# A change to a kernel

A Trainium2 kernel in raw Bass. Each change is traced through the code before it is run; then its result is given, and at the end why.

## The inputs

From the reference program:

~~~python
D_MODEL = 1024
BATCH = 1
SEQ = 256
DEPTH = 1
GRID_W = 64
CTX_LEN = 256
N_HEADS = 6
QK_NOPE_DIM = 128
QK_ROPE_DIM = 64
V_HEAD_DIM = 128
Q_LORA_RANK = 384
KV_LORA_RANK = 256
MLA_WIDTH = N_HEADS * V_HEAD_DIM
FOURIER_GROUPS = 4
FOURIER_GROUP_DIM = 64
FOURIER_WIDTH = FOURIER_GROUPS * FOURIER_GROUP_DIM
MIX_WIDTH = MLA_WIDTH + FOURIER_WIDTH
IN_PROJ_WIDTH = FOURIER_WIDTH + Q_LORA_RANK + KV_LORA_RANK + QK_ROPE_DIM
ROPE_BASE = 10000.0
Q_BLOCK = 128
N_EXPERTS = 32
TOP_K = 4
D_FF = 1024
SWIGLU_LIMIT = 7.0
SWIGLU_ALPHA = 1.702
EXPERT_BLOCK = 128
RMS_EPS = 1e-6
N_MOD = 6
DEPTH_2 = 2
HEAD_DIM = 64
MOBA_HEADS = D_MODEL // (2 * HEAD_DIM)
MOBA_BLOCK = 256
MOBA_TOPK = 3
NSA_HEADS = D_MODEL // (2 * HEAD_DIM)
NSA_KV_GROUPS = 2
NSA_HEADS_PER_GROUP = NSA_HEADS // NSA_KV_GROUPS
NSA_CMP_BLOCK = 32
NSA_CMP_STRIDE = 16
NSA_CMP_HIDDEN = 256
NSA_SLC_BLOCK = 64
NSA_TOPN = 16
NSA_WINDOW = 512
NSA_FORCE_SCORE = 1e6
FOX_HEADS = D_MODEL // HEAD_DIM
NEG_INF = -1e30
def setup_inputs(seed=0):
    out = dict(first_inputs(seed))
    for name, value in second_inputs(seed + 1).items():
        if name != "x":
            out[name + "_2"] = value
    return out
def setup_inputs(seed=0):
    import zlib
    import numpy as np
    out = dict(_drawn_inputs(seed))
    spreads = {}
    factors = {'norm_ffn_post': 3.228,
     'norm_q_lat': 7.241,
     'norm_kv_lat': 2.799,
     'b_router': 2.773,
     'b_gate': 8.0,
     'b_up': 8.0,
     'b_down': 8.0,
     'mix_norm_2': 5.627,
     'cmp_pos_k_2': 8.0,
     'final_norm_2': 2.869}
    for name, (base, spread) in spreads.items():
        noise = np.random.default_rng([zlib.crc32(name.encode()), seed]).standard_normal(out[name].shape)
        drawn = base * np.exp(spread * noise) if base else spread * noise
        out[name] = __import__('jax').numpy.asarray(drawn.astype(out[name].dtype))
    for name, factor in factors.items():
        out[name] = (out[name] * factor).astype(out[name].dtype)
    return out
~~~

## The kernel

This version passes the check below. Parts that the changes do not touch are left out, as marked.

~~~python
import math
from contextlib import ExitStack
import numpy as np
import concourse.bass as bass
import concourse.mybir as mybir
F32 = mybir.dt.float32
I32 = mybir.dt.int32
U32 = mybir.dt.uint32
ALU = mybir.AluOpType
ACT = mybir.ActivationFunctionType
AX = mybir.AxisListType.X
P = 128
# ... lines 13 to 34 left out
BUCKETS = 32
# ... lines 36 to 51 left out
LASTING = CONST["swap"][0]
def shape_constants():
    out = np.zeros((P, NCONST), np.float32)
    buckets = np.zeros((BUCKETS, 2, 512), np.float32)
# ... lines 56 to 74 left out
    strict = (n[:, None] < n[None, :]).astype(np.float32).reshape(QT, P, SEQ).transpose(1, 0, 2)
    put("tri", incl)
    put("stri", strict)
    half = ROPE // 2
    inv = (1.0 / (np.float32(10000.0) ** (np.arange(0, half, 2, dtype=np.float32) / np.float32(half)))).astype(np.float32)
    row = (n // 64).astype(np.float32)
    col = (n % 64).astype(np.float32)
    a = np.concatenate([row[:, None] * inv, col[:, None] * inv], axis=-1)
    put("cos", np.tile(np.repeat(np.cos(a).T, 2, axis=0), (2, 1)))
    put("sin", np.tile(np.repeat(np.sin(a).T, 2, axis=0), (2, 1)))
    big = 2 * np.pi * (np.outer(n, n) % SEQ) / SEQ
    norm = 1.0 / math.sqrt(SEQ * HD)
    put("ncos", (np.cos(big) * norm).reshape(QT, P, SEQ).transpose(1, 0, 2))
    put("nsin", (-np.sin(big) * norm).reshape(QT, P, SEQ).transpose(1, 0, 2))
    put("iota", np.tile(np.arange(P), (P, 1)))
    nf = np.maximum(n, 1).astype(np.float32)
    large = 16 + (np.log(nf / np.float32(16)) / np.float32(math.log(64)) * np.float32(16)).astype(np.int32)
    bucket = np.where(n < 16, n, np.minimum(large, BUCKETS - 1))
    fwd = np.zeros((BUCKETS, 512))
    fwd[bucket, n + 256] = 1.0
    buckets[:, 0] = fwd[:, ::-1]
    buckets[:, 1] = np.where(np.arange(512) <= 255, 0.0, NEG)
    q = n[:, None]
    put("causal", np.where(n[None, :] <= q, 0.0, NEG).reshape(QT, P, SEQ).transpose(1, 0, 2))
    end = np.arange(NCMP) * CMP_STRIDE + CMP_BLOCK - 1
    seen = end[None, :] <= q
    put("cmpvalid", seen.any(1).astype(np.float32).reshape(QT, P).T)
    put("twin", (np.arange(P)[:, None] % HD == np.arange(HD)[None, :]).astype(np.float32))
    put("heads16", (np.arange(P)[:, None] // 16 == np.arange(8)[None, :]).astype(np.float32))
    e = np.arange(EXPERTS)
    put("etri", (e[:, None] < e[None, :]).astype(np.float32))
    return out, buckets
def bcast_row(ap, n):
    return bass.AP(ap.tensor, ap.offset, [[0, P], [1, n]])
def stack(ap, p=P):
    return ap.rearrange("(c p) n -> p c n", p=p)
class Memory:
    def __init__(self, nc):
        self.nc = nc
        self.stack = ExitStack()
        self.of_stage, self.of_last = [], []
    def sb(self, name, shape, dt=F32):
        return self.stack.enter_context(self.nc.sbuf_tensor(name, shape, dt))
    def lasting(self, name):
        return self.stack.enter_context(self.nc.semaphore(name))
    def sem(self, name):
        context = self.nc.semaphore(name)
        s = context.__enter__()
        self.of_stage.append((context, s))
        return s
    def clear_last(self, pool):
        for _, s in self.of_last:
            pool.sem_clear(s)
    def end_stage(self):
        for context, _ in self.of_last:
            context.__exit__(None, None, None)
        self.of_stage, self.of_last = [], self.of_stage
def cst(m, name, rows=P, lo=0, n=None):
    at, width = CONST[name]
    src = m.consts
    if at >= LASTING:
        src, at = m.early, at - LASTING
    return src[0:rows, at + lo:at + (width if n is None else lo + n)]
def col(m, name, i=0, n=1):
    at, _ = ROWS[name]
    return m.cols[:, at + i:at + i + n]
def spread(ap, n):
    return ap.rearrange("p (a b) -> p a b", b=1).to_broadcast([ap.shape[0], ap.shape[1], n])
def stage_input(nc, m, t):
    s = m.stage = Memory(nc)
    rows = s.sb("rows", [P, P])
    ctx_sb = s.sb("ctx_sb", [P, QT, D])
    xn = m.hT[:].rearrange("p c n -> p (c n)").rearrange("p (i n) -> p i n", i=QT)
    hcT = s.sb("hcT", [P, C, SEQ])
    junk = s.sb("junk", [P, D])
    sums = s.sb("sums", [P, 16])
    std = s.sb("std", [P, 16])
    rstd = s.sb("rstd", [P, 16])
    silu = s.sb("silu32", [P, C, 32])
    mods = s.sb("mods", [P, 512])
# ... lines 155 to 161 stand in the diff
    late_in = m.sem("late_in")
    consts_in, rows_in, x_in, ctx_in, tab_in = (m.sem(n) for n in ("consts_in", "rows_in", "x_in", "ctx_in", "tab_in"))
    moda_in = [m.sem(f"moda_in{c}") for c in range(C)]
    win_in = [m.sem("win_in0"), m.sem("win_in1")]
    m.up_in = m.lasting("up_in")
    m.modb_in = [m.lasting(f"modb_in{c}") for c in range(4)]
    squares, stds, rstds, normed = (m.sem(n) for n in ("squares", "stds", "rstds", "normed"))
    rows_t, cols_ready, silu_ready, xt_ps, ctx_ps, moda_ps = (
        m.sem(n) for n in ("rows_t", "cols_ready", "silu_ready", "xt_ps", "ctx_ps", "moda_ps"))
    silu_zero, mods_ps, mods_sb = m.sem("silu_zero"), m.sem("mods_ps"), m.sem("mods_sb")
    modv_ready, gain_ready, hT_ready, hcT_ready = (m.sem(n) for n in ("modv_ready", "gain_ready", "hT_ready", "hcT_ready"))
    line_ps, line_ready = m.sem("line_ps"), m.sem("line_ready")
    proj_ps, lat_raw, rope_raw, lat_sq, lat_std, lat_rstd, lat_normed, lat_tps, lat_ready = (
        m.sem(n) for n in ("proj_ps", "lat_raw", "rope_raw", "lat_sq", "lat_std", "lat_rstd", "lat_normed", "lat_tps", "lat_ready"))
    m.toeplitz_out = m.lasting("toeplitz_out")
    ps = m.ps
    win = m.ring[:, 16:24, :]
    with nc.Block() as block:
        @block.gpsimd
        def _(pool):
            m.clear_last(pool)
            pool.memset(silu[:], 0.0).then_inc(silu_zero, 1)
        @block.sync
        def _(sp):
            early = 2 * P
            sp.dma_start(m.consts[:, 0:early], t["consts"][:, 0:early]).then_inc(consts_in, 16)
            sp.dma_start(tab[:], t["rel_bias_2"]).then_inc(tab_in, 16)
            sp.dma_start(buckets[:], t["buckets"]).then_inc(tab_in, 16)
            for name, src in (("pre", t["norm_attn_pre"]), ("mix", t["mix_norm_2"]), ("mlp", t["mlp_norm_2"]),
                              ("qlat", t["norm_q_lat"]), ("kvlat", t["norm_kv_lat"]), ("c", t["c"]),
                              ("cctx", t["c_ctx"]), ("bmod", t["b_mod"])):
                at, n = ROWS[name]
                flat = bass.AP(src.tensor, 0, [[P, n], [1, P]])
                sp.dma_start(rows[at:at + n, :], flat).then_inc(rows_in, 16)
            sp.dma_start(m.x[:], stack(t["x"][0])).then_inc(x_in, 16)
            sp.dma_start(ctx_sb[:], stack(t["ctx"][0])).then_inc(ctx_in, 16)
            for c in range(C):
                sp.dma_start(m.ring[:, 2 * c:2 * c + 2, :].rearrange("p a n -> p (a n)"),
                             t["w_mod"][0, c * P:(c + 1) * P, 0:2 * D]).then_inc(moda_in[c], 16)
            for i in range(2):
                src = stack(t["w_in"][0, 512 * i:512 * i + 512, :])
                sp.dma_start(win[:, 4 * i:4 * i + 4, 0:IN_W], src).then_inc(win_in[i], 16)
# ... lines 204 to 212 stand in the diff
                sp.dma_start(m.wqr[:, k, :].rearrange("p (h n) -> p h n", h=HEADS), src[:, :, NOPE:]).then_inc(m.up_in, 16)
            sp.dma_start(m.wkv[:], stack(t["w_kv_up"][0])).then_inc(m.up_in, 16)
            sp.wait_ge(mods_ps, 1)
            for c in range(4):
                sp.dma_start(m.ring[:, 4 * c:4 * c + 4, :].rearrange("p a n -> p (a n)"),
                             t["w_mod"][0, c * P:(c + 1) * P, 2 * D:]).then_inc(m.modb_in[c], 16)
            sp.wait_ge(late_in, 32)
        @block.scalar
        def _(act):
            def rms(src, i):
                act.activation(junk[:, 0:src.shape[1]], src, ACT.Square, accum_out=sums[:, i:i + 1]).then_inc(squares, 1)
            act.wait_ge(x_in, 16)
            for i in range(QT):
                if i:
                    act.wait_ge(squares, i)
                rms(m.x[:, i, :], i)
            act.wait_ge(ctx_in, 16)
            for i in range(QT):
                act.wait_ge(squares, QT + i)
                rms(ctx_sb[:, i, :], QT + i)
            act.wait_ge(squares, 4)
            act.wait_ge(m.init, 1)
            act.activation(std[:, 0:4], sums[:, 0:4], ACT.Sqrt, scale=1.0 / D, bias=m.eps[:, 0:1]).then_inc(stds, 1)
            act.wait_ge(cols_ready, 1)
            at = ROWS["c"][0]
            act.activation(m.silu[:].rearrange("p c s -> p s c"),
                           m.cols[:, at:at + 16].rearrange("p (s c) -> p s c", s=2), ACT.Silu).then_inc(silu_ready, 1)
            act.wait_ge(silu_ready, 1)
            act.wait_ge(silu_zero, 1)
# ... lines 242 to 247 stand in the diff
                act.activation(hcT[:, c, :], ps[:, 4 + c // 2, (c % 2) * SEQ:(c % 2 + 1) * SEQ], ACT.Identity,
                               bias=modv[:, c, 1:2], scale=gain[:, c, 1:2]).then_inc(hcT_ready, 1)
            act.wait_ge(proj_ps, 1)
            act.copy(qlat[:], ps[:, 0:2, 0:QLAT]).then_inc(lat_raw, 1)
            act.wait_ge(proj_ps, 2)
            act.copy(kvlat[:].rearrange("p a n -> p (a n)"), ps[:, 2:4, :].rearrange("p a n -> p (a n)")).then_inc(lat_raw, 1)
            act.wait_ge(lat_raw, 2)
            for i in range(QT):
                if i:
                    act.wait_ge(lat_sq, i)
                act.activation(junk[:, 0:QLAT], qlat[:, i, :], ACT.Square, accum_out=sums[:, 4 + i:5 + i]).then_inc(lat_sq, 1)
            for i in range(2 * QT):
                act.wait_ge(lat_sq, QT + i)
                act.activation(junk[:, 0:KVLAT], kvlat[:, i, :], ACT.Square, accum_out=sums[:, 6 + i:7 + i]).then_inc(lat_sq, 1)
            act.wait_ge(lat_sq, 6)
            act.activation(std[:, 4:6], sums[:, 4:6], ACT.Sqrt, scale=1.0 / QLAT, bias=m.eps[:, 0:1]).then_inc(lat_std, 1)
            act.activation(std[:, 6:10], sums[:, 6:10], ACT.Sqrt, scale=1.0 / KVLAT, bias=m.eps[:, 0:1]).then_inc(lat_std, 1)
            act.wait_ge(lat_tps, 1)
            for k in range(3):
                act.activation(m.qlatT[:, k, :], ps[:, k // 2, (k % 2) * SEQ:(k % 2 + 1) * SEQ], ACT.Copy,
                               scale=col(m, "qlat", k)).then_inc(lat_ready, 1)
            act.wait_ge(lat_tps, 2)
            for k in range(2):
                act.activation(m.kvlatT[:, k, :], ps[:, 2 + k, :], ACT.Copy, scale=col(m, "kvlat", k)).then_inc(lat_ready, 1)
        @block.vector
        def _(v):
            v.memset(m.eps[:, 0:1], EPS)
            v.memset(m.eps[:, 1:2], EPS2).then_inc(m.init, 1)
            v.wait_ge(rows_t, 1)
            v.tensor_copy(m.cols[:], ps[:, 7, 0:NROWS]).then_inc(cols_ready, 1)
            v.wait_ge(stds, 1)
            v.reciprocal(rstd[:, 0:4], std[:, 0:4]).then_inc(rstds, 1)
            v.wait_ge(rstds, 1)
            for i in range(QT):
                v.tensor_scalar(xn[:, i, :], m.x[:, i, :], rstd[:, i:i + 1], None, ALU.mult).then_inc(normed, 1)
            for i in range(QT):
# ... lines 284 to 290 stand in the diff
                v.tensor_tensor(modv[:, b:16:4, :], ps[:, 7, b * P:(b + 1) * P].rearrange("p (j s) -> p j s", j=4)[:, :, 0:2],
                                spread(col(m, "bmod", 0, 16)[:, b:16:4], 2), ALU.add).then_inc(modv_ready, 1)
            v.wait_ge(modv_ready, 4)
            v.scalar_tensor_tensor(gain[:], modv[:, 8:16, :], 1.0, spread(col(m, "pre", 0, 8), 2), ALU.add, ALU.mult).then_inc(gain_ready, 1)
            v.wait_ge(gain_ready, 1)
            v.wait_ge(xt_ps, 1)
            for c in range(C):
                v.tensor_scalar(m.hT[:, c, :], ps[:, c // 2, (c % 2) * SEQ:(c % 2 + 1) * SEQ], gain[:, c, 0:1],
                                modv[:, c, 0:1], ALU.mult, ALU.add).then_inc(hT_ready, 1)
            v.wait_ge(proj_ps, 3)
            v.tensor_copy(m.kropeT[:], ps[:, 4, :]).then_inc(rope_raw, 1)
            v.wait_ge(proj_ps, 4)
            v.tensor_copy(m.uT[:].rearrange("p a n -> p (a n)"), ps[:, 5, :]).then_inc(rope_raw, 1)
            v.wait_ge(lat_std, 2)
            v.reciprocal(rstd[:, 4:10], std[:, 4:10]).then_inc(lat_rstd, 1)
            v.wait_ge(lat_rstd, 1)
            for i in range(QT):
                v.tensor_scalar(qlat[:, i, :], qlat[:, i, :], rstd[:, 4 + i:5 + i], None, ALU.mult).then_inc(lat_normed, 1)
            for i in range(2 * QT):
                v.tensor_scalar(kvlat[:, i, :], kvlat[:, i, :], rstd[:, 6 + i:7 + i], None, ALU.mult).then_inc(lat_normed, 1)
        @block.tensor
        def _(pe):
            ident = cst(m, "ident")
            pe.wait_ge(consts_in, 16)
            pe.wait_ge(rows_in, 16 * len(ROWS))
            pe.transpose(ps[:, 7, 0:NROWS], rows[0:NROWS, :], ident[0:NROWS, 0:NROWS]).then_inc(rows_t, 1)
            pe.wait_ge(tab_in, 32)
            pe.matmul(ps[0:16, 6, :], tab[:], buckets[:, 0, :], start=True, stop=True).then_inc(line_ps, 1)
            pe.wait_ge(normed, QT)
            for c in range(C):
                for i in range(QT):
                    mm = pe.transpose(ps[:, c // 2, (c % 2) * SEQ + i * P:(c % 2) * SEQ + (i + 1) * P],
                                      xn[:, i, c * P:(c + 1) * P], ident)
            mm.then_inc(xt_ps, 1)
            pe.wait_ge(silu_ready, 2)
            for c in range(C):
                pe.wait_ge(moda_in[c], 16)
                for j in range(4):
                    mm = pe.matmul(ps[32 * j:32 * (j + 1), 5, :], silu[:, c, :],
                                   m.ring[:, 2 * c + j // 2, (j % 2) * 512:(j % 2 + 1) * 512], start=(c == 0), stop=(c == C - 1))
            mm.then_inc(mods_ps, 1)
            pe.wait_ge(mods_sb, 1)
            pe.wait_ge(cols_ready, 1)
            for b in range(4):
                mm = pe.transpose(ps[:, 7, b * P:(b + 1) * P], mods[:, b * P:(b + 1) * P], ident)
            mm.then_inc(moda_ps, 1)
            pe.wait_ge(modv_ready, 4)
            pe.wait_ge(line_ready, 1)
            pe.wait_ge(normed, 2 * QT)
            for c in range(C):
                for i in range(QT):
                    mm = pe.transpose(ps[:, 4 + c // 2, (c % 2) * SEQ + i * P:(c % 2) * SEQ + (i + 1) * P],
                                      ctx_sb[:, i, c * P:(c + 1) * P], ident)
            mm.then_inc(ctx_ps, 1)
            pe.wait_ge(hT_ready, C)
            for i in range(2):
                pe.wait_ge(win_in[i], 32)
            for i in range(QT):
                for c in range(C):
                    mm = pe.matmul(ps[:, i, 0:QLAT], m.hT[:, c, i * P:(i + 1) * P], win[:, c, FOUR:FOUR + QLAT],
                                   start=(c == 0), stop=(c == C - 1))
            mm.then_inc(proj_ps, 1)
            for i in range(2 * QT):
                if i == QT:
                    pe.wait_ge(hcT_ready, C)
                src = m.hT if i < QT else hcT
                for c in range(C):
                    mm = pe.matmul(ps[:, 2 + i // 2, (i % 2) * KVLAT:(i % 2 + 1) * KVLAT], src[:, c, (i % 2) * P:(i % 2 + 1) * P],
                                   win[:, c, FOUR + QLAT:FOUR + QLAT + KVLAT], start=(c == 0), stop=(c == C - 1))
            mm.then_inc(proj_ps, 1)
            for j, src in enumerate((m.hT, hcT)):
                for c in range(C):
                    mm = pe.matmul(ps[:, 4, j * SEQ:(j + 1) * SEQ], win[:, c, D - P:D], src[:, c, :], start=(c == 0), stop=(c == C - 1))
            mm.then_inc(proj_ps, 1)
            for j in range(2):
                for c in range(C):
                    mm = pe.matmul(ps[:, 5, j * SEQ:(j + 1) * SEQ], win[:, c, j * P:(j + 1) * P], m.hT[:, c, :],
                                   start=(c == 0), stop=(c == C - 1))
            mm.then_inc(proj_ps, 1)
            pe.wait_ge(lat_raw, 2)
# ... lines 371 to 385 left out
def stage_latent(nc, m, t):
# ... lines 387 to 400 left out
    ps = m.ps
# ... lines 402 to 415 left out
    with nc.Block() as block:
# ... lines 417 to 570 left out
        def _(v):
            cos, sin = cst(m, "cos"), cst(m, "sin")
            three = lambda a: a.rearrange("p (b n) -> p b n", b=1).to_broadcast([P, 3, SEQ])
# ... lines 574 to 577 left out
            v.tensor_tensor(m.kropeT[:, 0:SEQ], m.kropeT[:, 0:SEQ], turn[:, 768:1024], ALU.add).then_inc(rope_done, 1)
# ... lines 579 to 585 left out
            v.tensor_tensor(qrope[0:ROPE, 0:HEADS:2, :], qropeT[0:ROPE], mul[0:ROPE], ALU.add)
            v.tensor_tensor(qrope[ROPE:P, 1:HEADS:2, :], qropeT[ROPE:P], mul[ROPE:P], ALU.add).then_inc(rope_done, 1)
            def modulate(c):
# ... lines 589 to 594 left out
                v.scalar_tensor_tensor(acc, m.ring[:, a:a + 4, :].rearrange("p a n -> p (a n)"), m.silu[:, c, 0:1], acc,
                                       ALU.mult, ALU.add).then_inc(modb_done, 1)
# ... lines 597 to 632 left out
def stage_residual(nc, m, t):
# ... lines 634 to 640 left out
    ps = m.ps
    rows = m.ring[:, 20:24, :].rearrange("p a n -> p (a n)")
    r_post, r_ffn, r_fpost = (m.ring[:, j, :] for j in range(3))
    junk = m.ring[:, 4, :]
    sum_ps, sum_sb, mix_ps, mix_sq, mix_std, mix_inv, row_mul, mixed, added = (
        m.sem(n) for n in ("sum_ps", "sum_sb", "mix_ps", "mix_sq", "mix_std", "mix_inv", "row_mul", "mixed", "added"))
    x_sq, x_std, x_inv, h2_mul, h2_ready, h2_ps, h2T_ready = (
        m.sem(n) for n in ("x_sq", "x_std", "x_inv", "h2_mul", "h2_ready", "h2_ps", "h2T_ready"))
    with nc.Block() as block:
        @block.gpsimd
        def _(pool):
            m.clear_last(pool)
        @block.sync
        def _(sp):
            sp.dma_start(m.wr[:], stack(t["w_router"][0])).then_inc(m.router_in, 16)
            sp.dma_start(m.br[:], t["b_router"]).then_inc(m.router_in, 16)
            sp.wait_ge(mix_ps, 2)
            load_expert0(sp, m, t, (3, 4))
        @block.tensor
        def _(pe):
            ident, ones = cst(m, "ident"), cst(m, "ones")
            for j in range(4):
                pe.matmul(ps[:, 4 + j, :], ones, rows[:, 512 * j:512 * (j + 1)], start=True, stop=True).then_inc(sum_ps, 1)
            for i in range(2):
                pe.wait_ge(m.wout_in[i], 16)
            for i in range(QT):
                for half in range(2):
                    for c in range(C):
                        mm = pe.matmul(ps[:, 2 * i + half, :], m.hT[:, c, i * P:(i + 1) * P], m.ring[:, 12 + c, half * 512:(half + 1) * 512],
                                       start=(c == 0), stop=(c == C - 1))
                mm.then_inc(mix_ps, 1)
            for j in range(4):
                pe.wait_ge(sum_sb, j + 1)
                pe.matmul(ps[:, 4 + j, :], ones, rows[:, 2048 + 512 * j:2048 + 512 * (j + 1)], start=True, stop=True).then_inc(sum_ps, 1)
            pe.wait_ge(added, 2)
            for i in range(QT):
                pe.wait_ge(h2_ready, i + 1)
                if i == 0:
                    pe.wait_ge(sum_sb, 8)
                for c in range(C):
                    mm = pe.transpose(ps[:, 4 * i + c // 4, (c % 4) * P:(c % 4 + 1) * P], h2[:, i, c * P:(c + 1) * P], ident)
                mm.then_inc(h2_ps, 1)
        @block.scalar
        def _(act):
            for j in range(8):
                act.wait_ge(sum_ps, j + 1)
                act.copy(rows[:, 512 * j:512 * (j + 1)], ps[:, 4 + j % 4, :]).then_inc(sum_sb, 1)
                if j == 3:
                    for i in range(QT):
                        act.wait_ge(mix_ps, i + 1)
                        if i:
                            act.wait_ge(mix_sq, i)
                        act.activation(junk, ps[:, 2 * i:2 * i + 2, :].rearrange("p a n -> p (a n)"), ACT.Square,
                                       accum_out=stats[:, i:i + 1]).then_inc(mix_sq, 1)
                    act.wait_ge(mix_sq, 2)
                    act.activation(stats[:, 2:4], stats[:, 0:2], ACT.Sqrt, scale=1.0 / D, bias=m.eps[:, 0:1]).then_inc(mix_std, 1)
            for i in range(QT):
                act.wait_ge(added, i + 1)
                act.wait_ge(mix_sq, 2)
                if i:
                    act.wait_ge(x_sq, i)
                act.activation(junk, m.x[:, i, :], ACT.Square, accum_out=stats[:, 4 + i:5 + i]).then_inc(x_sq, 1)
            act.wait_ge(x_sq, 2)
            act.activation(stats[:, 6:8], stats[:, 4:6], ACT.Sqrt, scale=1.0 / D, bias=m.eps[:, 0:1]).then_inc(x_std, 1)
            for i in range(QT):
                act.wait_ge(h2_ps, i + 1)
                act.copy(m.hT[:, 0:4, i * P:(i + 1) * P], ps[:, 4 * i, :].rearrange("p (c n) -> p c n", c=4)).then_inc(h2T_ready, 1)
                act.copy(m.hT[:, 4:8, i * P:(i + 1) * P], ps[:, 4 * i + 1, :].rearrange("p (c n) -> p c n", c=4)).then_inc(h2T_ready, 1)
        @block.vector
        def _(v):
            v.wait_ge(m.rowvec_in, 48)
            v.wait_ge(sum_sb, 2)
            v.tensor_tensor(r_post, r_post, rows[:, 0:D], ALU.mult).then_inc(row_mul, 1)
            v.wait_ge(mix_std, 1)
            v.reciprocal(stats[:, 2:4], stats[:, 2:4]).then_inc(mix_inv, 1)
            v.wait_ge(mix_inv, 1)
            v.wait_ge(row_mul, 1)
            for i in range(QT):
                v.scalar_tensor_tensor(h2[:, i, :], ps[:, 2 * i:2 * i + 2, :].rearrange("p a n -> p (a n)"), stats[:, 2 + i:3 + i],
                                       r_post, ALU.mult, ALU.mult).then_inc(mixed, 1)
                v.wait_ge(mixed, i + 1)
# ... lines 722 to 727 stand in the diff
            v.wait_ge(x_inv, 1)
            v.wait_ge(row_mul, 3)
            v.wait_ge(added, 2)
            for i in range(QT):
                v.scalar_tensor_tensor(h2[:, i, :], m.x[:, i, :], stats[:, 6 + i:7 + i], r_ffn, ALU.mult, ALU.mult).then_inc(h2_mul, 1)
                v.wait_ge(h2_mul, i + 1)
                v.tensor_tensor(h2[:, i, :], h2[:, i, :], rows[:, D:2 * D], ALU.add).then_inc(h2_ready, 1)
def stage_route(nc, m, t):
    s = m.moe
    m.keys = s.sb("keys", [P, QT, PASSES])
    m.gates = s.sb("gates", [P, QT, PASSES])
    m.brows = s.sb("brows", [3 * EXPERTS, D])
    m.pick = s.sb("pick", [3 * EXPERTS, PASSES])
    m.table = s.sb("table", [1, PASSES + 1 + EXPERTS], I32)
    r = Memory(nc)
    wr, br = m.wr, m.br
    logit = r.sb("logit", [P, QT, EXPERTS])
    best = r.sb("best", [P, QT, 8])
    index = r.sb("index", [P, QT, 8], U32)
    indexf = r.sb("indexf", [P, QT, 8])
    mask = r.sb("mask", [P, QT, EXPERTS])
    gate = r.sb("gate", [P, QT, EXPERTS])
    gsum = r.sb("gsum", [P, 2 * QT])
    key = r.sb("key", [P, QT, EXPERTS])
    keyT = r.sb("keyT", [EXPERTS, QT, P])
    gateT = r.sb("gateT", [EXPERTS, QT, P])
    more = r.sb("more", [EXPERTS, 4])
    tmp = r.sb("tmp", [EXPERTS, 3, PASSES])
    pick = m.pick[0:EXPERTS, :]
    base = r.sb("base", [EXPERTS, PASSES])
    ps = m.ps
    logit_ps, logit_sb, top8, top_i, top_f, picked, peak, exped = (
        m.sem(n) for n in ("logit_ps", "logit_sb", "top8", "top_i", "top_f", "picked", "peak", "exped"))
    g_chain, rank_ps, key_ok, more_chain, more_ps, table_ok, turned_ps, turned_sb, spread_ps, spread_sb = (
        m.sem(n) for n in ("g_chain", "rank_ps", "key_ok", "more_chain", "more_ps", "table_ok", "turned_ps", "turned_sb",
                           "spread_ps", "spread_sb"))
    m.brows_in = m.lasting("brows_in")
    with nc.Block() as block:
        @block.gpsimd
        def _(pool):
            m.clear_last(pool)
        @block.sync
        def _(sp):
            load_expert0(sp, m, t, (0, 1, 5))
            for j, name in enumerate(("b_gate", "b_up", "b_down")):
                sp.dma_start(m.brows[EXPERTS * j:EXPERTS * (j + 1), :], t[name][0]).then_inc(m.brows_in, 16)
        @block.tensor
        def _(pe):
            ident, ones = cst(m, "ident"), cst(m, "ones")
            pe.wait_ge(m.router_in, 32)
            for i in range(QT):
                for c in range(C):
                    pe.matmul(ps[:, 0, i * EXPERTS:(i + 1) * EXPERTS], m.hT[:, c, i * P:(i + 1) * P], wr[:, c, :], start=(c == 0), stop=False)
                mm = pe.matmul(ps[:, 0, i * EXPERTS:(i + 1) * EXPERTS], ones[0:1, :], br[:], start=False, stop=True)
            mm.then_inc(logit_ps, 1)
            pe.wait_ge(picked, 8)
            for i in range(QT):
                for j in range(QT):
                    pe.matmul(ps[:, 1, i * EXPERTS:(i + 1) * EXPERTS], cst(m, "stri", P, j * SEQ + i * P, P), mask[:, j, :],
                              start=(j == 0), stop=(j == QT - 1))
            for j in range(QT):
                pe.matmul(ps[0:EXPERTS, 2, 0:1], mask[:, j, :], ones[:, 0:1], start=(j == 0), stop=(j == QT - 1))
            pe.matmul(ps[0:EXPERTS, 2, 1:2], cst(m, "etri", EXPERTS), ones[0:EXPERTS, 0:1], start=True, stop=True).then_inc(rank_ps, 1)
            pe.wait_ge(more_chain, 5)
            pe.matmul(ps[0:EXPERTS, 2, 2:3], cst(m, "etri", EXPERTS), more[:, 1:2], start=True, stop=True)
            pe.matmul(ps[0:1, 3, PASSES:PASSES + 1], more[:, 1:2], ones[0:EXPERTS, 0:1], start=True, stop=True)
            pe.matmul(ps[0:1, 3, PASSES + 1:PASSES + 1 + EXPERTS], more[:, 1:2], cst(m, "etri", EXPERTS), start=True, stop=True).then_inc(more_ps, 1)
            pe.wait_ge(key_ok, 1)
            pe.wait_ge(g_chain, 5)
            for i in range(QT):
                pe.transpose(ps[0:EXPERTS, 4, i * P:(i + 1) * P], key[:, i, :], ident)
                mm = pe.transpose(ps[0:EXPERTS, 4, (2 + i) * P:(3 + i) * P], gate[:, i, :], ident)
            mm.then_inc(turned_ps, 1)
            pe.wait_ge(more_chain, 9)
            pe.matmul(ps[0:1, 3, 0:PASSES], more[:, 3:4], pick, start=True, stop=True).then_inc(more_ps, 1)
            pe.wait_ge(turned_sb, 2)
            pe.wait_ge(more_chain, 10)
            for i in range(QT):
                pe.matmul(ps[:, 5, i * PASSES:(i + 1) * PASSES], keyT[:, i, :], pick, start=True, stop=False)
                pe.matmul(ps[:, 5, i * PASSES:(i + 1) * PASSES], ones[0:EXPERTS, :], base[:], start=False, stop=True)
# ... lines 808 to 819 left out
        def _(v):
# ... lines 821 to 833 left out
            for k in range(TOPK):
                for i in range(QT):
                    if k == 0:
                        v.tensor_scalar(mask[:, i, :], iota[:, 0:EXPERTS], indexf[:, i, 0:1], None, ALU.is_equal).then_inc(picked, 1)
                    else:
                        v.wait_ge(picked, QT * k)
                        v.scalar_tensor_tensor(mask[:, i, :], iota[:, 0:EXPERTS], indexf[:, i, k:k + 1], mask[:, i, :],
                                               ALU.is_equal, ALU.add).then_inc(picked, 1)
# ... lines 842 to 845 left out
            v.tensor_reduce(gsum[:, QT:2 * QT], gate[:], AX, ALU.add).then_inc(g_chain, 1)
# ... lines 847 to 855 left out
            v.tensor_scalar(more[:, 1:2], more[:, 0:1], float(SLOTS), 1.0, ALU.is_gt, ALU.add).then_inc(more_chain, 1)
            for n in range(2, SEQ // SLOTS):
                v.wait_ge(more_chain, n)
                v.scalar_tensor_tensor(more[:, 1:2], more[:, 0:1], float(n * SLOTS), more[:, 1:2], ALU.is_gt, ALU.add).then_inc(more_chain, 1)
            v.wait_ge(more_chain, SEQ // SLOTS)
            v.sem_inc(more_chain, 1)
            v.scalar_tensor_tensor(key[:].rearrange("p i n -> p (i n)"), ps[:, 1, 0:QT * EXPERTS], 1.0,
                                   mask[:].rearrange("p i n -> p (i n)"), ALU.add, ALU.mult).then_inc(table_ok, 1)
            v.wait_ge(table_ok, 1)
            v.tensor_scalar(key[:], key[:], -1.0, None, ALU.add).then_inc(key_ok, 1)
# ... lines 866 to 879 left out
            v.tensor_scalar(m.table[:, PASSES + 1:], ps[0:1, 3, PASSES + 1:PASSES + 1 + EXPERTS], -1.0, None, ALU.add).then_inc(table_ok, 1)
# ... lines 881 to 884 left out
def expert_rows(t, e, k):
# ... lines 886 to 889 left out
    return w[0, bass.ds(e, 1), k * 512:(k + 1) * 512, :].rearrange("e (p a) n -> p (e a) n", p=P)
def stage_experts(nc, m, t):
    s = m.moe
    h2, ps = m.h2, m.ps
# ... lines 894 to 920 left out
    with nc.Block() as block:
# ... lines 922 to 925 left out
        def _(sp):
            with sp.Fori(1, EXPERTS) as e:
                last = sp.value_load(m.table[0:1, bass.ds(e + (PASSES + 1), 1)], min_val=0, max_val=EXPERTS + SPARE)
# ... lines 929 to 935 left out
            src = stack(t["even_w_in_2"][0])
# ... lines 937 to 939 left out
            sp.dma_start(columns(0)[:, :, 0:384], src[:, :, KC:KC + 384]).then_inc(m.even_in[0], 16)
            sp.dma_start(columns(0)[:, :, 384:512], src[:, :, KWN:KWN + P]).then_inc(m.even_in[0], 16)
            sp.dma_start(columns(4), src[:, :, NQ:NQ + 512]).then_inc(m.even_in[1], 16)
            sp.wait_ge(xt_ps, n + 1)
            sp.dma_start(columns(8), src[:, :, MQ:MQ + 512]).then_inc(m.even_in[2], 16)
            sp.dma_start(columns(12), src[:, :, MK:MK + 512]).then_inc(m.even_in[3], 16)
        @block.tensor
        def _(pe):
# ... lines 948 to 993 left out
            with pe.Fori(0, n) as i:
                landed = pe.value_load(m.table[0:1, bass.ds(i, 1)], min_val=0, max_val=EXPERTS - 1) * 16 + 16
# ... lines 996 to 1033 left out
        def _(act):
            n = passes(act)
            zero = cst(m, "iota", P, 0, 1).to_broadcast([P, 512])
# ... lines 1037 to 1062 left out
        def _(v):
            n = passes(v)
            iota = cst(m, "iota", P, 0, SLOTS)
            twice = iota.rearrange("p (a n) -> p a n", a=1).to_broadcast([P, 2, SLOTS])
# ... lines 1067 to 1069 left out
            v.tensor_copy(now[0:2 * EXPERTS, :], m.pick[0:2 * EXPERTS, 0:1].to_broadcast([2 * EXPERTS, SLOTS])).then_inc(now_ok, 1)
            with v.Fori(0, n) as i:
                v.wait_ge(x_ps, i + 1)
                for j in range(QT):
                    ins = v.tensor_scalar(sel[:, j, :], iota, m.keys[:, j, bass.ds(i + 1, 1)], None, ALU.is_equal)
                ins.then_inc(sel_ok, 1)
                v.wait_ge(selt_ps, i)
                for j in range(QT):
                    ins = v.tensor_scalar(selg[:, j, :, :], twice, m.keys[:, j, bass.ds(i, 1)], m.gates[:, j, bass.ds(i, 1)],
# ... lines 1079 to 1081 left out
                v.tensor_copy(now[0:2 * EXPERTS, :], m.pick[0:2 * EXPERTS, bass.ds(i + 1, 1)].to_broadcast([2 * EXPERTS, SLOTS]))
                v.tensor_copy(now[2 * EXPERTS:, :], m.pick[2 * EXPERTS:, bass.ds(i, 1)].to_broadcast([EXPERTS, SLOTS])).then_inc(now_ok, 1)
# ... lines 1084 to 1089 left out
                v.scalar_tensor_tensor(u[:], u[:], 1.0, g[:], ALU.add, ALU.mult).then_inc(act_mul, 1)
# ... lines 1091 to 1096 left out
            for i in range(QT):
                v.scalar_tensor_tensor(yg[:, i, :], total(i), stats[:, 2 + i:3 + i], m.r_g2[:], ALU.mult, ALU.mult).then_inc(ymul, 1)
                v.wait_ge(ymul, i + 1)
                v.tensor_tensor(m.x[:, i, :], m.x[:, i, :], yg[:, i, :], ALU.add).then_inc(x2_done, 1)
# ... lines 1101 to 1108 left out
        S = self.banks(u)[0]
# ... lines 1110 to 1113 left out
        S = self.banks(u)[0]
# ... lines 1115 to 1185 left out
class Turnover:
# ... lines 1187 to 1199 left out
    def collect(self, v, k):
# ... lines 1201 to 1203 left out
        v.tensor_tensor(self.acc, self.acc, self.sq[:, k % 2, :], ALU.add).then_inc(self.acc_ok, 1)
    def vector(self, v, scale=None, tmp=None):
        for k in range(4):
            src = self.m.ps[:, self.banks[k], :]
            v.wait_ge(self.pair_ps, 4 * self.n + k + 1)
            if scale is not None:
                twice = scale.rearrange("p (a n) -> p a n", a=1).to_broadcast([P, 2, SEQ])
                v.tensor_tensor(tmp[:, k % 2, :].rearrange("p (a n) -> p a n", a=2), src.rearrange("p (a n) -> p a n", a=2), twice,
                                ALU.mult).then_inc(self.scaled, 1)
                v.wait_ge(self.scaled, k + 1)
                src = tmp[:, k % 2, :]
            v.tensor_tensor(self.pair(k), self.pair(k), src, ALU.add).then_inc(self.x_ok, 1)
# ... lines 1216 to 1218 left out
def stage_second(nc, m, t):
    s = Memory(nc)
    mixT = m.x[:].rearrange("p i n -> p (i n)").rearrange("p (c n) -> p c n", c=C)
    hT, ps, ring = m.hT, m.ps, m.ring
# ... lines 1223 to 1263 left out
    blocks = m.r_g2[:].rearrange("p (j k n) -> p j k n", j=2, k=16)
# ... lines 1265 to 1303 left out
        m.sem(f"c_{n}") for n in ("ps", "bias", "peak", "sub", "exp", "sum", "inv", "gated", "ready", "pt", "taken"))
# ... lines 1305 to 1319 left out
    with nc.Block() as block:
# ... lines 1321 to 1328 left out
        def _(sp):
            src = stack(t["even_w_in_2"][0])
            for a, lo, n in ((0, VSL, 128), (128, VWN, 128), (256, GZ, 24)):
                sp.dma_start(wv[:, :, a:a + n], src[:, :, lo:lo + n]).then_inc(wv_in, 16)
            sp.wait_ge(m.toeplitz_out, 16)
            def toeplitz(dst, h, n, done):
                for i in range(QT):
                    rows = bass.AP(t["toeplitz"].tensor, h * P * 512 + SEQ - 1 - P * i, [[510, P], [P * 512, n], [1, (i + 1) * P]])
                    sp.dma_start(dst[:, :, i * P:i * P + (i + 1) * P], rows).then_inc(done, 16)
            toeplitz(toe_n, 8, 6, toe_n_in)
            toeplitz(toe(14), 14, 2, toe_n_in)
            with nc.allow_non_contiguous_dma(reason="small columns"):
                for j, name in enumerate(("cmp_pos_k_2", "cmp_pos_v_2")):
                    flat = bass.AP(t[name].tensor, 0, [[1, P], [P, 16]])
# ... lines 1343 to 1349 left out
            sp.dma_start(w_mv, src[:, :, MV:MV + 512]).then_inc(mv_in, 16)
            sp.wait_ge(proj_ps, 1 + ORDER.index("nq3"))
            toeplitz(toe_m, 0, 8, toe_m_in)
# ... lines 1353 to 1362 left out
            def mlp(layer):
                with sp.Fori(1, GROUPS // 2) as i:
                    for b in range(2):
                        sp.wait_ge(up_ps, i * 2 + (GROUPS * layer + b - 1))
                        sp.dma_start(mlp_w1[b], W1[layer][:, :, bass.ds(i * 1024 + b * 512, 512)]).then_inc(w1_in[b], 16)
                        sp.wait_ge(down_ps, i * 2 + (DOWNS * layer + b - 1))
                        sp.dma_start(mlp_w2[b], W2[layer][bass.ds(i * 2 + b, 1)].rearrange("g p c n -> p (g c) n")).then_inc(w2_in[b], 16)
# ... lines 1370 to 1401 left out
        def _(pe):
# ... lines 1403 to 1662 left out
            def scores_f(u):
# ... lines 1664 to 1668 left out
                attn.scores(pe, 12 + u, fqT[:, u, :], fkT[:, u, :], lambda hd: (
                    cst(m, "ident", P, HD * hd + u, 1)[HD * hd:HD * (hd + 1), :].to_broadcast([HD, P]), ncumT[HD * hd:HD * (hd + 1), :]))
# ... lines 1671 to 1769 left out
        def _(act):
# ... lines 1771 to 1808 left out
            for h in range(2):
                again = ps[:, b, 64 * h + 32:64 * h + 64].rearrange("p (g a n) -> p g a n", g=2, a=1).to_broadcast([P, 2, 4, 16])
# ... lines 1811 to 1908 left out
        def _(v):
# ... lines 1910 to 1945 left out
            def biased(u, h):
# ... lines 1947 to 1949 left out
                for i in range(QT):
                    ins = v.tensor_tensor(attn.part(u, i), attn.raw(u, i), toe(h)[:, :, i * P:i * P + (i + 1) * P], ALU.add)
# ... lines 1952 to 1961 left out
            v.tensor_scalar(gates[:], gates[:], 1.0, None, ALU.add).then_inc(gates_ok, 1)
# ... lines 1963 to 1978 left out
            for j, src in enumerate((kcT, vcT)):
                for g in range(2):
                    for half in range(2):
                        tok = src[:, g, 16 * half:16 * half + 240].rearrange("p (n k) -> p k n", k=16)[:, 0:16:2, :]
                        v.tensor_tensor(blocks[:, j, 8 * half:8 * half + 8, g * 16:g * 16 + NCMP], tok,
                                        spread(pos[:, j, 8 * half:8 * half + 8], NCMP), ALU.add).then_inc(blocks_ok, 1)
# ... lines 1985 to 1998 left out
            v.tensor_tensor(vbd, vrep[:].rearrange("p (a n) -> p a n", a=1).to_broadcast([P, 8, HD]), spread(cst(m, "heads16"), HD),
# ... lines 2000 to 2003 left out
            for i in range(QT):
# ... lines 2005 to 2009 left out
                v.tensor_tensor(out[:, :, 0:3, :], raw[:, :, 0:3, :], toe_n.rearrange("p (q h) n -> p h q n", h=2)[:, :, :, late], ALU.add)
                v.tensor_tensor(out[:, :, 3, :], raw[:, :, 3, :], toe(14)[:, :, late], ALU.add).then_inc(c_bias, 1)
# ... lines 2012 to 2017 left out
            v.tensor_reduce(ctop[:, 1, :], probC[:].rearrange("p (h n) -> p h n", n=16), AX, ALU.add).then_inc(c_sum, 1)
# ... lines 2019 to 2037 left out
            for j in range(2):
# ... lines 2039 to 2041 left out
                v.tensor_tensor(out, out, ps[:, b, :], ALU.add).then_inc(got_v, 1)
# ... lines 2043 to 2061 left out
            v.tensor_scalar(r2b[:], ps[:, 4, 0:SEQ], 1.0 / D, EPS2, ALU.mult, ALU.add).then_inc(var_ok, 1)
# ... lines 2063 to 2080 left out
            def fox_biased(u):
# ... lines 2082 to 2084 left out
                for i in range(QT):
                    for hd in range(2):
                        ins = v.scalar_tensor_tensor(attn.part(n, i)[:, hd, :], attn.raw(n, i)[:, hd, :], cumq[:, i, HD * hd + u:HD * hd + u + 1],
                                                     cst(m, "causal", P, i * SEQ, (i + 1) * P), ALU.add, ALU.add)
# ... lines 2089 to 2093 left out
            for i in range(QT):
                v.scalar_tensor_tensor(z[:, i, :], ps[:, 0, i * 16:(i + 1) * 16], small[:, 4 + i:5 + i], bf, ALU.mult, ALU.add).then_inc(z_ok, 1)
# ... lines 2096 to 2139 left out
            v.tensor_scalar(small[:, 8:10], ps[:, 0, 0:2], 1.0 / D, EPS2, ALU.mult, ALU.add).then_inc(var_ok, 1)
# ... lines 2141 to 2145 left out
            for i in range(QT):
                v.wait_ge(last_ps, i + 1)
                v.wait_ge(xb_ok, 4)
                v.scalar_tensor_tensor(m.x[:, i, :], ps[:, 2 + 2 * i:4 + 2 * i, :].rearrange("p a n -> p (a n)"), small[:, 8 + i:9 + i],
                                       m.x[:, i, :], ALU.mult, ALU.add).then_inc(fx_ok, 1)
# ... lines 2151 to 2155 left out
def program(nc, t):
# ... lines 2157 to 2165 left out
    m.ps = m.stack.enter_context(nc.psum_tensor("ps", [P, 8, 512], F32))
    m.init = m.lasting("init")
    m.silu = m.sb("silu", [P, C, 2])
    m.r_g2 = m.sb("r_g2", [P, D])
# ... lines 2170 to 2185 left out
def kernel(**inputs):
# ... lines 2187 to 2195 left out
    t["buckets"] = nc.dram_tensor("in_buckets", (BUCKETS, 2, 512), F32, kind="ExternalInput").ap()
    t["consts"] = nc.dram_tensor("in_consts", (P, NCONST), F32, kind="ExternalInput").ap()
    t["toeplitz"] = nc.dram_tensor("toeplitz", (16, P * 512), F32, kind="Internal").ap()
# ... lines 2199 to 2202 left out
~~~

## The check

Each version is built for the chip and then run in the instruction-level simulator with its race detector on. The run must end, and the outputs must be finite and agree with the reference within bounds. A version can fail by a data race, a semaphore race, a deadlock, NaN or inf, wrong values, a read of memory that it has not written, or a refusal by the build. The simulator fills memory that was never written with NaN and refuses most reads of bytes that still belong to an earlier tile.

## Change 1, to the kernel above

~~~diff
--- before.py
+++ after.py
@@ -155,7 +155,7 @@
     modv = s.sb("modv", [P, 16, 2])
     gain = s.sb("gain", [P, C, 2])
     buckets = s.sb("buckets", [BUCKETS, 2, 512])
-    line = s.sb("line", [16, 512])
+    line = m.r_g2[0:16, 0:512]
     tab = s.sb("tab", [BUCKETS, 16])
     qlat = s.sb("qlat", [P, QT, QLAT])
     kvlat = s.sb("kvlat", [P, 2 * QT, KVLAT])
@@ -204,9 +204,6 @@
                 sp.dma_start(win[:, 4 * i:4 * i + 4, IN_W:D], src[:, :, IN_W - ROPE:IN_W]).then_inc(win_in[i], 16)
             sp.dma_start(m.consts[:, early:], t["consts"][:, early:LASTING]).then_inc(late_in, 16)
             sp.dma_start(m.early[:], t["consts"][:, LASTING:]).then_inc(late_in, 16)
-            sp.wait_ge(line_ready, 1)
-            src = line[:, 0:511].rearrange("h (a n) -> h a n", a=1).to_broadcast([16, P, 511])
-            sp.dma_start(bass.AP(t["toeplitz"].tensor, 0, [[P * 512, 16], [511, P], [1, 511]]), src).then_inc(m.toeplitz_out, 16)
             for k in range(3):
                 src = t["w_q_up"][0, k * P:(k + 1) * P, :].rearrange("p (h n) -> p h n", h=HEADS)
                 sp.dma_start(m.wq[:, k, :].rearrange("p (h n) -> p h n", h=HEADS), src[:, :, 0:NOPE]).then_inc(m.up_in, 16)
@@ -242,6 +239,9 @@
             act.copy(silu[:, :, 0:2], m.silu[:]).then_inc(silu_ready, 1)
             act.wait_ge(mods_ps, 1)
             act.copy(mods[:], ps[:, 5, :]).then_inc(mods_sb, 1)
+            act.wait_ge(line_ready, 1)
+            src = line[:, 0:511].rearrange("h (a n) -> h a n", a=1).to_broadcast([16, P, 511])
+            act.dma_start(bass.AP(t["toeplitz"].tensor, 0, [[P * 512, 16], [511, P], [1, 511]]), src).then_inc(m.toeplitz_out, 16)
             act.wait_ge(gain_ready, 1)
             act.wait_ge(ctx_ps, 1)
             for c in range(C):
@@ -284,7 +284,7 @@
                 v.tensor_scalar(ctx_sb[:, i, :], ctx_sb[:, i, :], rstd[:, 2 + i:3 + i], None, ALU.mult).then_inc(normed, 1)
             v.wait_ge(line_ps, 1)
             v.wait_ge(tab_in, 32)
-            v.tensor_tensor(line[:], ps[0:16, 6, :], buckets[0:16, 1, :], ALU.add).then_inc(line_ready, 1)
+            v.tensor_tensor(line, ps[0:16, 6, :], buckets[0:16, 1, :], ALU.add).then_inc(line_ready, 1)
             v.wait_ge(moda_ps, 1)
             v.wait_ge(cols_ready, 1)
             for b in range(4):
@@ -722,6 +722,7 @@
                 v.tensor_tensor(m.x[:, i, :], m.x[:, i, :], h2[:, i, :], ALU.add).then_inc(added, 1)
             v.wait_ge(sum_sb, 8)
             v.scalar_tensor_tensor(r_ffn, rows[:, 2 * D:3 * D], 1.0, r_ffn, ALU.add, ALU.mult).then_inc(row_mul, 1)
+            v.wait_ge(m.toeplitz_out, 16)
             v.tensor_tensor(m.r_g2[:], rows[:, 3 * D:4 * D], r_fpost, ALU.mult).then_inc(row_mul, 1)
             v.wait_ge(x_std, 1)
             v.reciprocal(stats[:, 6:8], stats[:, 6:8]).then_inc(x_inv, 1)
~~~

### Trace

1. The diff, hunk by hunk.
 - `line` changes from a private [16, 512] tensor to `m.r_g2[0:16, 0:512]`, a view of a lasting [128, 1024] F32 tensor.
 - SP loses the wait on `line_ready` and the DMA into `toeplitz`.
 - ACT gains both, between `act.copy(mods[:], ...)` and the wait on `gain_ready`.
 - The vector write uses `line` instead of `line[:]`.
 - In `stage_residual`, the vector engine gains `v.wait_ge(m.toeplitz_out, 16)` before writing `m.r_g2[:]`.

2. Is the view legal and already allocated? `program` creates `m.r_g2` beside `m.silu` and before later setup; `stage_input` uses `m.silu` in the same way. The exact call line is left out. The view is an AP of 16 partitions by 512 columns, and `ps[0:16, 6, :]` and `buckets[0:16, 1, :]` are both 16 by 512. All three start at partition 0 and the dtype stays F32.

3. Does the DMA address the right bytes? The source has 16 partitions from dim 0, then step 0 with count 128, then 511 contiguous elements; only the row pitch changes, from 512 to 1024 elements. The highest column read is 510, all of it written by the vector add. The destination for each head ends at 127*511 + 511 = 65408, below 65536, so heads do not overlap and no destination element is named twice. The broadcast is on the source only. Each run is 2044 bytes, giving 2048 runs over 16 engines, 128 plus the semaphore descriptor per engine. The Trainium skill's page on DMA puts the HWDGE limit at 65,535 and allows plain copies from ACT.

4. Can ACT's new wait block a producer? The line add needs `line_ps`, `tab_in` at 32 and the preceding vector work, which needs `stds` and `ctx_in`. ACT has issued `stds` long before. `line_ps` comes from PE after `rows_t` and `tab_in`. `mods_sb` is also posted before ACT's wait. PE's later wait on `line_ready`, before the ctx transposes, sees the same single increment. No cycle forms.

5. Is the read of `line` ordered after the vector write? `line_ready` is attached to the `tensor_tensor`, and ACT waits on it before issuing. That edge is complete.

6. What did SP's removed wait protect? After it came loads into `m.wq`, `m.wqr` and `m.wkv`, then a wait on `mods_ps`, then ring slots 0 to 15. The ring loads overwrite `moda` weights; `mods_ps` rises with PE's last matmul over them, so that order remains. `win` is slots 16 to 23, untouched. Could the three weight buffers share bytes with something read early, such as `rows`, `tab` or `buckets`? Their declarations are left out. Printed views in this stage name only `m.hT`, `m.ring` and, for `line`, `m.r_g2` as shared storage, and nothing printed ties the weights to any of them. No conflict is shown.

7. Who else writes `m.r_g2` while the DMA may still read it? Block end does not prove the DMA landed, since nothing in this stage waits on `toeplitz_out`. The next printed writer is the vector operation in `stage_residual`, over all 128 rows and 1024 columns, which includes the 16 by 512 source. Immediately before it stands the wait for 16. One DMA adds exactly 16 to this semaphore, so full arrival is required, not a partial count. The interior of `stage_latent` is partly left out; no printed line there touches `r_g2`.

8. Is the added vector wait safe? Its producer was issued two stages earlier and depends on nothing in the residual stage. `toeplitz_out` is `lasting`, hence outside `of_stage` and `clear_last`. The value only rises from 0 to 16, and SP waits for the same 16 in `stage_second`.

9. Does moving queues harm the readers of `toeplitz`? SP's reads follow `sp.wait_ge(m.toeplitz_out, 16)`, which is a completion wait, so the order never rested on a shared queue. `blocks` in `stage_second` reuses `r_g2` after the expert stage, later still. `m.r_g2` is fully rewritten before the experts multiply by it, so no relative-bias values leak into the gains.

10. What remains about semaphore reuse and space? `line_ready` is stage-scoped, with ACT and PE both past it before the stage ends and its clear follows in the next. Removing the private tensor frees 2 KiB per partition.

11. Weighing: no fault emerges. The riskiest access is the residual write to `m.r_g2` over the DMA's source, closed by `v.wait_ge(m.toeplitz_out, 16)`. Residual doubt lies in unseen aliases of the weight buffers. The forecast is a pass.

Verdict before the run: it passes the check (chance of passing: 88 in 100).

### Result

The version passed the check. It also gave the right result on a Trainium2 chip.

## Why change 1 passed

A near version failed with a data race:

~~~text
RaceCondition: Single-core race (core 0)
WRITE(r_g2) without proper synchronization with prior op READ(r_g2) that updates toeplitz_out to 16, but this WRITE only waited on toeplitz_out >= 0. The prior op is SDMA packets on HWDGE queue of Activation (qActDynamicHW) engines 0,1,2,3,4,5,6,7,8,9,10,11,12,13,14,15 (#0 on engine 0).
Prior Instruction I-117 : ACT DMACopy wait:S[line_ready]>=1 out=[dt.float32@toeplitz_set:[[65536, 16], [511, 128], [1, 511]]] in=[dt.float32@r_g2_set:[[1024, 16], [0, 128], [1, 511]]] queue=qActDynamicHW mode=Copy oob_is_err=True cce_op=AluOpType.bypass single_packet=False ant_dge_precooked=True  update:S[toeplitz_out]+=16
[cut]
~~~

From that version to this one:

~~~diff
--- before.py
+++ after.py
@@ -723,4 +723,5 @@
             v.wait_ge(sum_sb, 8)
             v.scalar_tensor_tensor(r_ffn, rows[:, 2 * D:3 * D], 1.0, r_ffn, ALU.add, ALU.mult).then_inc(row_mul, 1)
+            v.wait_ge(m.toeplitz_out, 16)
             v.tensor_tensor(m.r_g2[:], rows[:, 3 * D:4 * D], r_fpost, ALU.mult).then_inc(row_mul, 1)
             v.wait_ge(x_std, 1)
~~~

The change makes `line` a view of `m.r_g2`, so the DMA into `toeplitz` now reads bytes that a later stage overwrites. The place most easily broken is `v.tensor_tensor(m.r_g2[:], rows[:, 3 * D:4 * D], r_fpost, ALU.mult)` in `stage_residual`. The added `v.wait_ge(m.toeplitz_out, 16)` stands right before it. The DMA carries `.then_inc(m.toeplitz_out, 16)`, and the Trainium skill's page on DMA states that only the full 16 means all its data has landed; a finished write implies a finished read of the source.

The near version lacks only that wait. Its message names the pair: the ACT DMACopy I-117, reading `r_g2_set:[[1024, 16], [0, 128], [1, 511]]`, and a WRITE(r_g2) that "only waited on toeplitz_out >= 0". The rule comes from the message and that page: a compute write over a queued DMA's source has to be ordered after the DMA's read of it, and a wait on the DMA's full completion count gives that order. Before the change, `line` was a tensor of its own, so the `r_g2` write shared no bytes with the DMA source.

The producing side holds too: `act.wait_ge(line_ready, 1)` precedes the DMA, and the vector add increments `line_ready` itself. Readers of `toeplitz` wait for 16 in `stage_second`.

The trace in hindsight. The forecast was right. Step 7 decided it: it found the overwriting instruction and the wait that covers it. Recounted: the last destination element per head is 127*511 + 510 = 65407, and step 3's 65408 is the length; 16*128 = 2048 runs of 2044 bytes, 128 per engine over 16 engines, which the message lists as 0 to 15. Steps 2, 6 and 7 rested partly on left-out lines: the call of `stage_input` in `program` (the creation of `m.r_g2` is printed), the weight buffers' declarations and the inside of `stage_latent`. The pass settles in the simulator that no race or deadlock arises there, and the chip run gave the right result.

To carry over. When a DMA's source moves from a private tensor into a lasting buffer, find the next writer of that buffer, in later stages too, and check that it is ordered after the DMA's read, for example by a wait for the DMA's full completion count.
